# A change to a kernel

A Trainium2 kernel in raw Bass. Each change is traced through the code before it is run; then its result is given, and at the end why.

## The inputs

From the reference program:

~~~python
D_MODEL = 1024
BATCH = 1
SEQ = 512
DEPTH = 1
D_MIX = 1024
POOL_WINDOWS = (2, 4, 8, 16)
POOL_WIDTH = 512
POOL_GROUP = POOL_WIDTH // len(POOL_WINDOWS)
N_HEADS = 8
N_KV_HEADS = 2
HEAD_DIM = 64
ATTN_WIDTH = N_HEADS * HEAD_DIM
KV_WIDTH = N_KV_HEADS * HEAD_DIM
N_IDX_HEADS = 8
IDX_DIM = 64
TOPK_MAX = 256
ROPE_THETA = 10000.0
Q_BLOCK = 128
EPS = 1e-6
SPLITS = (POOL_WIDTH, POOL_WIDTH, ATTN_WIDTH, KV_WIDTH, KV_WIDTH, ATTN_WIDTH,
          N_IDX_HEADS * IDX_DIM, IDX_DIM, N_IDX_HEADS)
D_IN_PROJ = 2888
PLE_DIM = 256
MLA_HEADS = 8
QK_NOPE_DIM = 64
QK_ROPE_DIM = 32
V_HEAD_DIM = 64
Q_LORA_RANK = 384
KV_LORA_RANK = 256
CONV_CHANNELS = 512
CONV_WIDTH = 31
MLA_WIDTH = MLA_HEADS * V_HEAD_DIM
D_MIX_2 = MLA_WIDTH + CONV_CHANNELS
IN_PROJ_DIM = Q_LORA_RANK + KV_LORA_RANK + QK_ROPE_DIM + 2 * CONV_CHANNELS
D_FF = 2816
FFN_CONV_WIDTH = 3
NORM_EPS = 1e-6
_drawn_inputs = setup_inputs
def setup_inputs(seed=0):
    out = dict(first_inputs(seed))
    for name, value in second_inputs(seed + 1).items():
        if name != "x":
            out[name + "_2"] = value
    return out
def setup_inputs(seed=0):
    import zlib
    import numpy as np
    out = dict(_drawn_inputs(seed))
    spreads = {}
    factors = {'b_ada': 4.308,
     'q_norm_w': 6.878,
     'k_norm_w': 7.204,
     'g_q_a_2': 6.939,
     'g_kv_a_2': 3.761,
     'conv_b_2': 32.814,
     'conv_ln_b_2': 55.007,
     'ffn_dw_b_2': 8.0,
     'g_ple_2': 3.846,
     'conv_ln_g_2': 8.0,
     'g_ffn_post_2': 2.74}
    for name, (base, spread) in spreads.items():
        noise = np.random.default_rng([zlib.crc32(name.encode()), seed]).standard_normal(out[name].shape)
        drawn = base * np.exp(spread * noise) if base else spread * noise
        out[name] = __import__('jax').numpy.asarray(drawn.astype(out[name].dtype))
    for name, factor in factors.items():
        out[name] = (out[name] * factor).astype(out[name].dtype)
    return out
~~~

## The kernel

This version passes the check below. Parts that the changes do not touch are left out, as marked.

~~~python
from contextlib import ExitStack
import concourse.bass as bass
import numpy as np
from concourse import mybir
ALU = mybir.AluOpType
ACT = mybir.ActivationFunctionType
F32 = mybir.dt.float32
F32R = mybir.dt.float32r
I32 = mybir.dt.int32
P = 128
T = 512
NT = T // P
D = 1024
KD = D // P
EPS = 1e-6
NEG = -1e30
TAKEN = -3e38
HD = 64
TOPK = min(256, T // 4)
FF = 2816
NJ = FF // P
CW = 31
CP = 32
SCALE1 = HD ** -0.5
SCALE2 = 96 ** -0.5
GATE, VALUE = (0, 1, 10, 11), (2, 3, 12, 13)
DVE_CONV = 3
RAWS = 3
HIS = 3
QORD = (3, 2, 0, 1)
SOFF = {3: 0, 2: 512, 0: 896, 1: 1024}
TOFF = {0: 0, 1: 512, 3: 896, 2: 1024}
QB = (("n", 0), ("n", 1), ("r", 0), ("n", 2), ("n", 3), ("r", 1))
INV2PI = float(np.float32(1 / (2 * np.pi)))
ROUND = 1.5 * 2 ** 23
_c1 = 6.28125
TWOPI = (_c1, float(np.uint32(np.float32(2 * np.pi - _c1).view(np.uint32) & 0xFFFFF000).view(np.float32)))
TWOPI = TWOPI + (float(np.float32(2 * np.pi - TWOPI[0] - TWOPI[1])),)
PI32 = float(np.nextafter(np.float32(np.pi), np.float32(0)))
U0, GP0, Q0, K0, V0, GA0, QI0, KI0, WI0, E1 = 0, 512, 1024, 1536, 1664, 1792, 2304, 2816, 2880, 2888
C_ID, C_R64, C_R32, C_TRI, C_HS, C_ONE, C_FREQ, C_RC, C_COS, C_SIN, C_END = (
    0, 128, 256, 384, 896, 898, 900, 901, 917, 1429, 1941)
VECS = [("c", 8), ("norm_w", 8), ("b_ada", 24), ("pool_scale", 4), ("g_mix_pre_2", 8), ("g_mix_post_2", 8),
# ... lines 44 to 46 left out
NV = sum(n for _, n in VECS)
def stream():
    def cols(c0, c1):
        return np.arange(c0, c1)
    out = [("ada", [("w_ada", k * P, (k + 2) * P, np.concatenate([cols(c, c + 512), cols(D + c, D + c + 512)]))])
           for c in (0, 512) for k in range(0, KD, 2)]
    def w(name, rows, columns):
        out.append(("w", [(name, rows[0], rows[1], columns)]))
# ... lines 55 to 105 left out
def build(nc, a, out):
    ctx = ExitStack()
    with ctx:
        def sb(name, shape, dt=F32):
            return ctx.enter_context(nc.sbuf_tensor(name, shape, dt))
        def sem(name):
            return ctx.enter_context(nc.semaphore(name))
        spot = [(nc.sbuf_base + 63) // 64 * 64]
        def place(name, shape, dt=F32, at=None):
            size = int(np.prod(shape[1:])) * 4
            off = spot[0] if at is None else at
            if at is None:
                spot[0] += (size + 31) // 32 * 32
            return nc.alloc_sbuf_tensor_at(name, shape, dt, offset=off), off
# ... lines 120 to 122 left out
        R, _ = place("R", [P, KD, T])
# ... lines 124 to 129 left out
        M, _ = place("M", [P, 4 * T + 16])
        con, _ = place("con", [P, C_END])
# ... lines 132 to 136 left out
        ps = ctx.enter_context(nc.psum_tensor("ps", [P, 8, 512], F32))
        def av(tile, n=1, w=T, of=A):
            lo = int(tile * T)
            return of[:, lo:lo + n * w].rearrange("p (n w) -> p n w", n=n)
        def ar(tile, n):
            return av(tile, n, of=Ar)
# ... lines 143 to 151 left out
        def col(name, i=0, n=1):
            return vec[:, vat[name] + i:vat[name] + i + n]
# ... lines 154 to 168 left out
        qiT, kid, kiw, sc = av(0, 4), av(4)[:, 0], av(5)[:, 0], av(6, 4)
# ... lines 170 to 196 left out
        p2 = [A[:, at:at + 1280] for at in (int(8.25 * T), int(10.75 * T), int(18.25 * T))]
# ... lines 198 to 220 left out
        W_FFN = len(wchunk) - NJ - 2 * KD - 5
        W_DOWN = W_FFN + NJ
# ... lines 223 to 233 left out
        def takers(order):
            first, done, count = {}, [], {"A": 0, "D": 0}
            for i, (name, e) in enumerate(order):
                first.setdefault(name, i)
                count[e] += 1
                done.append((e, count[e]))
            return first, done
# ... lines 241 to 272 left out
        s_mh, s_ml = sem("s_mh"), sem("s_ml")
# ... lines 274 to 280 left out
        def bank(name, i):
            return (first[name] + i) % 4
        def took(eng, name, i):
            e, v = done_at[first[name] + i]
            eng.wait_ge(s_ev[e], v)
        def abank(name, i=0):
            return 5 + (afirst[name] + i) % 3
        def atook(eng, name, i=0):
            e, v = adone_at[afirst[name] + i]
            eng.wait_ge(s_aev[e], v)
        def filled(eng, name, i):
            eng.wait_ge(s_blk, first[name] + i + 1)
            return ps[:, bank(name, i), :]
        def afilled(eng, name, i=0):
            eng.wait_ge(s_aux, afirst[name] + i + 1)
            return ps[:, abank(name, i), :]
        def used(eng, w):
            if W_DOWN <= w < W_DOWN + 2 * KD and (w - W_DOWN) % 2 == 0:
                eng.wait_ge(s_half, (w - W_DOWN) // 2 + 1)
            else:
                eng.wait_ge(s_blk, chunk_end[w])
        def idx_item(n):
            return n % 12 // 4 + 1, 4 * (n // 12) + n % 4
        def gate_block(i):
            return ("plg", i) if i < 4 else ("plh", i - 4) if i < 8 else ("pli", i - 8)
        def obank(pair):
            return 3 if pair % 2 == 0 else 7
        block = ctx.enter_context(nc.Block())
        @block.sync
        def _(sp):
            sp.dma_start(vec[:, :], a["vecs"]).then_inc(s_vec, 16)
            for i in range(4):
                sp.dma_start(R[:, 2 * i:2 * i + 2, :], a["xT"][2 * i:2 * i + 2].rearrange("k p t -> p k t")) \
                    .then_inc(s_x[i], 16)
                if i == 0:
                    sp.dma_start(con[:, 0:C_COS], a["con"][:, 0:C_COS]).then_inc(s_con, 16)
            for ci, (kind, src, k, n) in enumerate(chunks):
                if ci == 10:
                    sp.dma_start(con[:, C_COS:C_END], a["con"][:, C_COS:C_END]).then_inc(s_trig, 16)
                if ci >= RAWS:
                    if chunks[ci - RAWS][0] == "w":
# ... lines 322 to 343 left out
            def link(ins):
                pc[0] += 1
                ins.then_inc(pch, 1)
                g.wait_ge(pch, pc[0])
# ... lines 348 to 420 left out
        def _(act):
            f = nc.scalar.activation
            ac, hw, sqn, rt = [0], [0], [0], [0]
            def link(ins):
                ac[0] += 1
                ins.then_inc(ach, 1)
                act.wait_ge(ach, ac[0])
            def hi(n=1):
                for _ in range(n):
                    w = hw[0]
                    ci = wchunk[w]
                    act.wait_ge(s_raw[ci % RAWS], landed[ci])
                    if w >= HIS:
                        used(act, w - HIS)
                    k, nn = chunks[ci][2:]
                    f(whi[:, w % HIS, 0:k * nn], raw[:, ci % RAWS, 0:k * nn], ACT.Copy).then_inc(s_hi, 1)
                    hw[0] += 1
            def square(tile, src, signal=None, depth=1):
                if sqn[0] >= depth:
                    act.wait_ge(s_cs, sqn[0] - depth + 1)
                sqn[0] += 1
                return f(tile, src, ACT.Square).then_inc(signal or s_sq, 1)
            def root(n=NT):
                rt[0] += 1
                act.wait_ge(s_v, rt[0])
                f(nrm[:, 1, 0:n], nrm[:, 0, 0:n], ACT.Sqrt).then_inc(s_rt, 1)
# ... lines 447 to 462 left out
            hi(1)
            f(kiw[0:72, :], filled(act, "kiw", 0)[0:72, :], ACT.Copy).then_inc(evA, 1)
            for i in range(2):
                f(qiT[:, i, :], filled(act, "qi", i), ACT.Copy).then_inc(evA, 1)
            hi(1)
            act.wait_ge(s_ki, 1)
            link(f(kid[HD:P, :], kid[0:HD, :], ACT.Copy))
            f(kh, kid, ACT.Copy).then_inc(s_kh, 1)
            def high_qi(i):
                act.wait_ge(s_qi, i + 1)
                for h in (2 * i, 2 * i + 1):
                    b0 = HD * (h % 2)
                    f(qs[b0:b0 + HD, h, :], qiT[b0:b0 + HD, i, :], ACT.Copy).then_inc(s_qsh, 1)
            def relus(n0, n1):
                for n in range(n0, n1):
                    wd = (idx_item(n)[0] + 1) * P
                    src = afilled(act, "idx", n)
                    if n >= 2:
                        act.wait_ge(s_idx, n - 1)
                    f(rl[:, n % 2, 0:wd], src[:, 0:wd], ACT.Relu, scale=HD ** -0.5).then_inc(s_aev["A"], 1)
            def q_out(i):
                src = filled(act, "q", i)
                link(f(qT[:, i, :], src, ACT.Copy, scale=col("q_norm_w")))
                square(gat[:, i, :], src, evA, 99)
# ... lines 487 to 489 left out
            for i in range(2, 4):
                f(qiT[:, i, :], filled(act, "qi", i), ACT.Copy).then_inc(evA, 1)
            hi(1)
            relus(0, 6)
# ... lines 494 to 537 left out
            for h in range(8):
                b0 = HD * (h % 2)
                f(Bh[b0:b0 + HD, h, :], qT[b0:b0 + HD, h // 2, :], ACT.Copy).then_inc(s_qh, 1)
                if h == 3:
                    for i in range(4):
                        atook(act, "pool", i)
                        f(pmh[:, i, :], uT[:, i, :], ACT.Copy).then_inc(s_mh, 1)
            def attention(base, scale_of, p, pT, out_pair, between):
                def evac(h):
                    for b, wd in enumerate((512, 512, 256)):
                        act.wait_ge(s_pt, base * 24 + 3 * h + b + 1)
                        if b == 0 and h >= 2:
                            act.wait_ge(s_pv, base * 8 + h - 1)
                        f(pT[h % 2][:, 512 * b:512 * b + wd], ps[:, b, 0:wd], ACT.Copy).then_inc(s_pc, 1)
                for h in range(8):
                    act.wait_ge(s_nb, base * 8 + h + 1)
                    for qt in QORD:
                        o, w = SOFF[qt], (qt + 1) * P
                        f(p[h % 3][:, o:o + w], p[h % 3][:, o:o + w], ACT.Exp, bias=nb[:, h % 2, qt:qt + 1],
                          scale=scale_of(h, qt), accum_out=sm[:, h % 2, qt:qt + 1]).then_inc(s_exp, 1)
                    if h:
                        evac(h - 1)
                    if h >= 3 and h % 2:
                        out_pair(h // 2 - 1)
                    between(h)
                evac(7)
                out_pair(3)
            def out1(pair):
                act.wait_ge(s_ao, pair + 1)
                f(aoh[:, pair, :], ao, ACT.Copy).then_inc(s_mh, 1)
            attention(0, lambda h, qt: rqs[:, qt, h:h + 1], p1, pT1, out1, lambda h: None)
            act.wait_ge(s_ang, 2)
# ... lines 570 to 579 left out
            def gates(j0):
                for j in (j0, j0 + 1):
                    took(act, "in2", GATE[j])
                    f(gt2[:, j % 2, :], gt2[:, j % 2, :], ACT.Sigmoid).then_inc(s_sg, 1)
# ... lines 584 to 616 left out
            for i in range(4):
                f(v2[:, i, :], filled(act, "v2", i), ACT.Copy).then_inc(evA, 1)
            def out2(pair):
                act.wait_ge(s_pv, 8 + 2 * pair + 2)
                f(Bh[:, pair, :], ps[:, obank(pair), :], ACT.Copy).then_inc(s_mh, 1)
            attention(1, lambda h, qt: SCALE2, p2, pT2, out2, lambda h: hi(h == 2))
            for j in range(4):
# ... lines 624 to 668 left out
            def high3(k):
                act.wait_ge(s_h3, k + 1)
                f(h3h[:, k, :], R[:, k, :], ACT.Copy).then_inc(s_hh, 1)
# ... lines 672 to 690 left out
        def _(pe):
            mm = nc.tensor.matmul
            an, bn = [0], [0]
            def begin(name, i):
                b = first[name] + i
                assert b == bn[0], (name, i, b, bn[0])
                bn[0] += 1
                if b >= 4:
                    e, v = done_at[b - 4]
                    pe.wait_ge(s_ev[e], v)
                return ps[:, b % 4, :]
            def abegin(name, i=0):
                b = afirst[name] + i
                assert b == an[0], (name, i, b, an[0])
                an[0] += 1
                if b >= 3:
                    e, v = adone_at[b - 3]
                    pe.wait_ge(s_aev[e], v)
                return ps[:, 5 + b % 3, :]
            def exact(dst, wh, wl, xh, xl, start, stop):
                mm(dst, wh, xh, start=start, stop=False)
                mm(dst, wh, xl, start=False, stop=False)
                return mm(dst, wl, xh, start=False, stop=stop)
            def weights(w, sel):
                ci = wchunk[w]
                k, n = chunks[ci][2:]
                pe.wait_ge(s_lo, ci + 1)
                h = whi[:, w % HIS, 0:k * n].rearrange("p (k n) -> p k n", k=k)
                lo = wlo[:, ci % RAWS, 0:k * n].rearrange("p (k n) -> p k n", k=k)
                return [(sel(h[:, i, :]), sel(lo[:, i, :])) for i in range(k)]
            def cols_of(c0, c1):
                return lambda v: v[:, c0:c1]
            def product(dst, wts, movers, k0=0, k1=None, start=True, stop=True):
                k1 = len(wts) if k1 is None else k1
                for k in range(k0, k1):
                    xh, xl, wait = movers[k]
                    if wait:
                        pe.wait_ge(*wait)
                    ins = exact(dst, *wts[k], xh, xl, start and k == k0, stop and k == k1 - 1)
                return ins
            def sums(tile, k, n):
                for t in range(NT):
                    ins = mm(ps[:, 4, t:t + 1], tile[:, t * P:(t + 1) * P], ones,
                             start=(k == 0 and t == 0), stop=(k == n - 1), skip_group_check=True)
                return ins
            def spread(name, rcol):
                dst = abegin(name)
                for t in range(NT):
                    ins = nc.tensor.transpose(dst[:, t * P:(t + 1) * P], rcol[:, t:t + 1].to_broadcast([P, P]), ident)
                ins.then_inc(s_aux, 1)
            def kcol(n):
                return keep[:, 8 * n:8 * n + NT]
            sqs = [0]
            def sum_sq(tile, k, n, free=None, via=None):
                if via is None:
                    sqs[0] += 1
                    pe.wait_ge(s_sq, sqs[0])
                else:
                    took(pe, *via)
                if free:
                    pe.wait_ge(*free)
                sums(tile, k, n).then_inc(s_cs, 1)
            pe.wait_ge(s_con, 16)
            for k in range(KD):
                sum_sq(sqx[k % 2], k, KD)
            pe.wait_ge(s_rs, 1)
            spread("n0", kcol(0))
            for g in range(2):
                pe.wait_ge(s_lo, 4 * g + 4)
                dst = abegin("mod", g)
                for c in range(8):
                    ins = mm(dst[:, c:c + 1], acc[:, (8 * g + c) * P:(8 * g + c + 1) * P], ones, start=True, stop=True)
                ins.then_inc(s_aux, 1)
            h1 = [(Bh[:, k, :], Bl[:, k, :], (s_hl, k + 1)) for k in range(KD)]
            w = [0]
            def chunk(names, movers=h1, step=P):
                for n, (name, i) in enumerate(names):
                    product(begin(name, i), weights(w[0], cols_of(n * step, (n + 1) * step)), movers) \
                        .then_inc(s_blk, 1)
                w[0] += 1
            group = [(begin("kiw", 0)[0:72, :], weights(0, cols_of(0, 72))),
                     (begin("qi", 0), weights(1, cols_of(0, P))), (begin("qi", 1), weights(1, cols_of(P, 2 * P)))]
            for k in range(KD):
                for dst, wts in group:
                    ins = product(dst, wts, h1, k, k + 1, start=(k == 0), stop=(k == KD - 1))
                    if k == KD - 1:
                        ins.then_inc(s_blk, 1)
            w[0] = 2
            took(pe, "kiw", 0)
            mm(abegin("kirot")[0:HD, :], rot64[0:HD, 0:HD], kiw[0:HD, :], start=True, stop=True).then_inc(s_aux, 1)
            dst = abegin("wiT")
            for t in range(NT):
                ins = nc.tensor.transpose(dst[:, 8 * t:8 * t + 8], kiw[64:72, t * P:(t + 1) * P], ident[64:72, 64:72])
            ins.then_inc(s_aux, 1)
            def turn(name, i, rot, src, of):
                took(pe, *of)
                mm(abegin(name, i), rot, src, start=True, stop=True).then_inc(s_aux, 1)
            for i in range(2):
                turn("qirot", i, rot64, qiT[:, i, :], ("qi", i))
            chunk([("qi", 2), ("qi", 3)])
            for i in range(2, 4):
                turn("qirot", i, rot64, qiT[:, i, :], ("qi", i))
            def woven(names, n):
                for b, (name, i) in enumerate(names):
                    dst, wts = begin(name, i), weights(w[0], cols_of(b * P, (b + 1) * P))
                    for k in range(KD):
                        ins = product(dst, wts, h1, k, k + 1, start=(k == 0), stop=(k == KD - 1))
                        if k == KD - 1:
                            ins.then_inc(s_blk, 1)
                        if k < 6:
# ... lines 801 to 803 left out
                            pe.wait_ge(s_qs, h + 1)
                            mm(to, qs[:, h, qt * P:wd], kh[:, 0:wd], start=True, stop=False)
                            mm(to, qs[b0:b0 + HD, h, qt * P:wd], kl[b0:b0 + HD, 0:wd], start=False,
                               stop=True).then_inc(s_aux, 1)
                            n += 1
# ... lines 809 to 813 left out
            def head_sums(i, tile, via):
                took(pe, *via)
                for t in range(NT):
                    ins = mm(ps[:, 4, t * 10 + 2 * i:t * 10 + 2 * i + 2], tile[:, t * P:(t + 1) * P],
                             con[:, C_HS:C_HS + 2], start=(i == 0 and t == 0), stop=True, skip_group_check=True)
                return ins
            pe.wait_ge(s_v, 1)
# ... lines 821 to 849 left out
            def pool(i):
                pe.wait_ge(s_pld, i + 1)
                mm(abegin("pool", i), wpt[:, i, :], uT[:, i, :], start=True, stop=True).then_inc(s_aux, 1)
            pool(0)
            chunk([("gp", 2), ("gp", 3)])
            for i in range(1, 4):
                pool(i)
            def attention(base, scores, values, p, pT, pair_free):
                def qk(h):
                    for n, qt in enumerate(QORD):
                        b = (4, 5, 5, 6)[n]
                        if h and n != 2:
                            pe.wait_ge(s_msk, base * 32 + 4 * (h - 1) + (1, 3, 3, 4)[n])
                        o = SOFF[qt] % 512
                        scores(h, qt, ps[:, b, o:o + (qt + 1) * P]).then_inc(s_qk, 1)
                def turn_p(h):
                    pe.wait_ge(s_pn, base * 32 + 4 * h + 4)
                    for b, kts in enumerate(((0,), (1, 3), (2,))):
                        if h:
                            pe.wait_ge(s_pc, base * 24 + 3 * (h - 1) + b + 1)
                        for kt in kts:
                            for qt in range(kt, NT):
                                o = TOFF[kt] % 512 + P * (qt - kt)
                                s = SOFF[qt] + P * kt
                                ins = nc.tensor.transpose(ps[:, b, o:o + P], p[h % 3][:, s:s + P], ident)
                        ins.then_inc(s_pt, 1)
                def pv(h):
                    if h % 2 == 0 and h >= 4:
                        pe.wait_ge(*pair_free(h // 2 - 2))
                    pe.wait_ge(s_pc, base * 24 + 3 * h + 3)
                    for kt in range(NT):
                        ins = mm(ps[HD * (h % 2):HD * (h % 2) + HD, obank(h // 2), P * kt:T], values(h, kt),
                                 pT[h % 2][:, TOFF[kt]:TOFF[kt] + T - P * kt], start=(kt == 0), stop=(kt == NT - 1),
                                 skip_group_check=True)
                    ins.then_inc(s_pv, 1)
                qk(0)
                qk(1)
                for h in range(8):
                    if h < 6:
                        qk(h + 2)
                    if h:
                        pv(h - 1)
                    turn_p(h)
                pv(7)
            def scores1(h, qt, dst):
                b0, n = HD * (h % 2), (qt + 1) * P
                pe.wait_ge(s_ql, 2 + h + 1)
                mm(dst, Bh[:, h, qt * P:n], Bl[:, h // 4, 0:n], start=True, stop=False)
                return mm(dst, Bh[b0:b0 + HD, h, qt * P:n], Bl[b0:b0 + HD, 2 + h // 4, 0:n], start=False, stop=True)
# ... lines 899 to 911 left out
            hg = [(Bh[:, k, :], Bl[:, k, :], (s_hl, 8 + k + 1)) for k in range(KD)]
            product(begin("in2", 0), weights(w[0], cols_of(0, P)), hg).then_inc(s_blk, 1)
            for j in (6, 7):
                sum_sq(sqy[j % 2], j, KD)
            product(begin("in2", 1), weights(w[0], cols_of(P, 2 * P)), hg).then_inc(s_blk, 1)
            w[0] += 1
            pe.wait_ge(s_rs, 3)
# ... lines 919 to 921 left out
            for i in range(2):
                sum_sq(sq2[i % 2], i, 3, (s_v, 3))
            product(begin("in2", 8), weights(w[0], cols_of(0, P)), hg).then_inc(s_blk, 1)
            sum_sq(sq2[0], 2, 3)
            product(begin("in2", 9), weights(w[0], cols_of(32, 160)), hg).then_inc(s_blk, 1)
            w[0] += 1
            sum_sq(sq2[1], 0, 2, (s_v, 4))
            sum_sq(sq2[0], 1, 2)
            product(begin("in2", 10), weights(w[0], cols_of(0, P)), hg).then_inc(s_blk, 1)
            turn("krrot", 0, rot32, kro, ("in2", 9))
            pe.wait_ge(s_rs, 4)
            spread("n3", kcol(3))
            pe.wait_ge(s_rs, 5)
            spread("n4", kcol(4))
            product(begin("in2", 11), weights(w[0], cols_of(P, 2 * P)), hg).then_inc(s_blk, 1)
            w[0] += 1
            chunk([("in2", 12), ("in2", 13)], hg)
# ... lines 939 to 942 left out
            for i in range(4):
                product(begin("kn", i), weights(w[0], cols_of(P * i, P * i + P)), kvn).then_inc(s_blk, 1)
            for i in range(2):
                turn("q2rot", i, rot32, qro[:, i, :], ("qb", 3 * i + 2))
            for t in range(NT):
                wts = weights(w[0], cols_of(512, 1024))
                dst = begin("v2", t)
                for k in range(2):
                    sl = slice(t * P, (t + 1) * P)
                    (wh, wl), (xh, xl, _) = wts[k], kvn[k]
                    mm(dst, xh[:, sl], wh, start=(k == 0), stop=False)
                    mm(dst, xh[:, sl], wl, start=False, stop=False)
                    ins = mm(dst, xl[:, sl], wh, start=False, stop=(k == 1))
                ins.then_inc(s_blk, 1)
            w[0] += 1
            def scores2(h, qt, dst):
                b0, r0 = HD * (h % 2), 32 * (h % 4)
                q0, n = qt * P, (qt + 1) * P
                mm(dst, qno[b0:b0 + HD, h // 2, q0:q0 + P], kno[b0:b0 + HD, h // 2, 0:n], start=True, stop=False)
                return mm(dst, qro[r0:r0 + 32, h // 4, q0:q0 + P], kro[r0:r0 + 32, 0:n], start=False, stop=True,
                          tile_position=(r0, 0))
            for i in range(4):
                took(pe, "v2", i)
            atook(pe, "q2rot", 1)
            pe.wait_ge(s_kr4, 3)
            pe.wait_ge(s_q2, 2)
            attention(1, scores2, lambda h, kt: v2[:, kt, HD * h:HD * h + HD], p2, pT2,
                      lambda pair: (s_ml, 8 + pair + 1))
            mixer2 = [(Bh[:, k, :], Bl[:, k, :], (s_ml, 8 + k + 1)) for k in range(KD)]
            pe.wait_ge(s_ml, 12)
            halves = []
            for i in range(4):
                halves.append((begin("mix", i), weights(w[0] + i // 2, cols_of(P * (i % 2), P * (i % 2) + P))))
                if i == 1:
                    pe.wait_ge(s_v, 5)
                    for j in range(4):
                        if j < DVE_CONV:
                            pe.wait_ge(s_cv, j + 1)
                        else:
                            pe.wait_ge(s_cvp, j - DVE_CONV + 1)
                        ins = sums(cacc[:, j, :], j, 4)
                    ins.then_inc(s_mus, 1)
                if i < 3:
                    product(*halves[i], mixer2, 0, 4, stop=False)
                if i == 1:
                    pe.wait_ge(s_mu, 1)
                    spread("lnm", mu)
            for j in range(4):
                sum_sq(v2[:, j, :], j, 4)
            product(*halves[3], mixer2, 0, 2, stop=False)
            pe.wait_ge(s_rs, 6)
            spread("lnv", kcol(5))
            product(*halves[3], mixer2, 2, 4, start=False, stop=False)
            for i in range(4):
                product(*halves[i], mixer2, 4, 8, start=False).then_inc(s_blk, 1)
                if i >= 2:
                    sum_sq(sq2[i % 2], i - 2, KD, (s_v, 6), via=("mix", i - 2))
# ... lines 1000 to 1008 left out
            h2 = [(Bh[:, k, :], Bl[:, k, :], (s_hl, 21 + k + 1)) for k in range(KD)]
            pair = [(begin("ffn", i), weights(w[0], cols_of(P * i, P * i + P))) for i in range(2)]
            for k in range(KD):
                for i in range(2):
                    ins = product(*pair[i], h2, k, k + 1, start=(k == 0), stop=(k == KD - 1))
                    if k == KD - 1:
                        ins.then_inc(s_blk, 1)
# ... lines 1016 to 1023 left out
            for e in range(KD):
                dst = begin("down", e)
                product(dst, weights(w[0], cols_of(0, P)), ff[0:11], stop=False).then_inc(s_half, 1)
                product(dst, weights(w[0] + 1, cols_of(0, P)), ff[11:22], start=False).then_inc(s_blk, 1)
                w[0] += 2
                if e:
# ... lines 1030 to 1047 left out
            def gate(dst, t, k):
                sl = slice(t * P, (t + 1) * P)
                wh, wl = wts[k]
                mm(dst, h3h[:, k, sl], wh, start=(k == 0), stop=False)
                mm(dst, h3h[:, k, sl], wl, start=False, stop=False)
                return mm(dst, h3l[:, k, sl], wh, start=False, stop=(k == KD - 1))
# ... lines 1054 to 1080 left out
        def _(dve):
# ... lines 1082 to 1084 left out
            def link(ins):
                dc[0] += 1
                ins.then_inc(dch, 1)
                dve.wait_ge(dch, dc[0])
            def lo(n=1):
                for _ in range(n):
                    w = lw[0]
                    ci = wchunk[w]
                    assert ci == ci_at[0], (ci, ci_at[0])
                    dve.wait_ge(s_hi, w + 1)
                    k, m = chunks[ci][2:]
                    src = raw[:, ci % RAWS, 0:k * m]
                    v.tensor_tensor(wlo[:, ci % RAWS, 0:k * m], src, whi[:, w % HIS, 0:k * m].bitcast(F32),
                                    ALU.subtract).then_inc(s_lo, 1)
                    lw[0] += 1
                    ci_at[0] += 1
            def ada(dst, k0, parts, width, cont):
                ci = ci_at[0]
                dve.wait_ge(s_raw[ci % RAWS], landed[ci])
                for i in range(parts):
                    src = raw[:, ci % RAWS, i * width:(i + 1) * width]
                    c = csil[:, k0 + i:k0 + i + 1]
                    if i == 0 and not cont:
                        ins = v.tensor_scalar(dst, src, c, None, ALU.mult)
                    else:
                        ins = v.scalar_tensor_tensor(dst, src, c, dst, ALU.mult, ALU.add)
                    if i < parts - 1:
                        link(ins)
                ins.then_inc(s_lo, 1)
                ci_at[0] += 1
                dve.wait_ge(s_lo, ci_at[0])
            def variance(src, n, count=NT):
                v.tensor_scalar(nrm[:, 0, 0:count], src, 1.0 / n, EPS, ALU.mult, ALU.add).then_inc(s_v, 1)
            def rstd(dst, count=NT):
                nn[0] += 1
                dve.wait_ge(s_rt, nn[0])
                va, ro, r, tt = (nrm[:, i, 0:count] for i in range(4))
                link(v.reciprocal(r, ro))
                link(v.tensor_tensor(tt, r, r, ALU.mult))
                link(v.tensor_tensor(tt, tt, va, ALU.mult))
                link(v.tensor_scalar(tt, tt, -0.5, 1.5, ALU.mult, ALU.add))
                return v.tensor_tensor(dst, r, tt, ALU.mult)
            def norm(summed, count, idx):
                dve.wait_ge(s_cs, summed)
                variance(ps[:, 4, 0:NT], count)
                rstd(keep[:, 8 * idx:8 * idx + NT]).then_inc(s_rs, 1)
            def rope(dst, src, name, i, parts=P, cos=cosT, sin=sinT, tmp=(t1, t2)):
                rot = afilled(dve, name, i)
                link(v.tensor_tensor(tmp[0][0:parts, :], src, cos[0:parts, :], ALU.mult))
                v.tensor_tensor(tmp[1][0:parts, :], rot[0:parts, :], sin[0:parts, :], ALU.mult).then_inc(aevD, 1)
                atook(dve, name, i)
                return v.tensor_tensor(dst, tmp[0][0:parts, :], tmp[1][0:parts, :], ALU.add)
            dve.wait_ge(s_con, 16)
            dve.wait_ge(s_vec, 16)
            dve.wait_ge(s_csil, 1)
            def halves(x):
                return x.rearrange("p (a g c) -> p g a c", a=2, g=2)
            def modulation(g):
                mod = afilled(dve, "mod", g)
                v.tensor_tensor(halves(mtmp)[:, g], mod[:, 0:8].rearrange("p (a c) -> p a c", a=2),
                                halves(col("b_ada", 0, 16))[:, g], ALU.add).then_inc(aevD, 1)
                atook(dve, "mod", g)
                v.scalar_tensor_tensor(mcol[:, 4 * g:4 * g + 4], mtmp[:, 8 + 4 * g:12 + 4 * g], 1.0,
                                       col("norm_w", 4 * g, 4), ALU.add, ALU.mult).then_inc(s_mod, 1)
            def low1(k):
                dve.wait_ge(s_hh, k + 1)
                v.tensor_tensor(Bl[:, k, :], xr[:, k, :], Bh[:, k, :].bitcast(F32), ALU.subtract).then_inc(s_hl, 1)
            for g in range(2):
                for k in range(0, KD, 2):
                    ada(acc[:, g * D:(g + 1) * D], k, 2, D, k > 0)
                    if g == 0 and k == 2:
                        norm(8, D, 0)
                    if g == 1 and k == 2:
                        modulation(0)
                    if g == 1 and k >= 4:
                        low1(k - 4)
                        low1(k - 3)
            modulation(1)
            lo(2)
            for k in range(4, KD):
                low1(k)
            lo(1)
            def gate_ada(g):
                dve.wait_ge(s_gr[g % 2], 16 * (g // 2 + 1))
                if g:
                    dve.wait_ge(s_ga, g)
                for i in range(2):
                    src, c = gbuf[g % 2][:, i * D:(i + 1) * D], csil[:, 2 * g + i:2 * g + i + 1]
                    if g == i == 0:
                        ins = v.tensor_scalar(gacc, src, c, None, ALU.mult)
                    else:
                        ins = v.scalar_tensor_tensor(gacc, src, c, gacc, ALU.mult, ALU.add)
                    if i == 0:
                        link(ins)
                ins.then_inc(s_ga, 1)
            gate_ada(0)
            gate_ada(1)
            dve.wait_ge(s_trig, 16)
            took(dve, "kiw", 0)
            rope(kid[0:HD, :], kiw[0:HD, :], "kirot", 0, HD).then_inc(s_ki, 1)
            v.tensor_scalar(small[:, 48:80], afilled(dve, "wiT")[:, 0:32], 8 ** -0.5, None, ALU.mult).then_inc(aevD, 1)
            atook(dve, "wiT")
            def rope_qi(i):
                took(dve, "qi", i)
                if i:
                    dve.wait_ge(s_qi, i)
                rope(qiT[:, i, :], qiT[:, i, :], "qirot", i).then_inc(s_qi, 1)
            def low_qi(h):
                b0 = HD * (h % 2)
                dve.wait_ge(s_qsh, h + 1)
                v.tensor_tensor(qs[HD - b0:2 * HD - b0, h, :], qiT[b0:b0 + HD, h // 2, :],
                                qs[b0:b0 + HD, h, :].bitcast(F32), ALU.subtract).then_inc(s_qs, 1)
# ... lines 1197 to 1208 left out
            def topk(n):
                for _ in range(n):
                    seen = []
                    for qt in range(1, NT):
# ... lines 1213 to 1215 left out
                        dc[0] += 1
                        seen.append(dc[0])
                    for qt in range(1, NT):
                        s = sc[:, qt, 0:(qt + 1) * P]
# ... lines 1220 to 1229 left out
            for n in range(24):
# ... lines 1231 to 1234 left out
                if h == 0:
                    v.tensor_scalar(dst, r, wcol, None, ALU.mult).then_inc(s_idx, 1)
                else:
                    dve.wait_ge(s_idx, n)
# ... lines 1239 to 1277 left out
            def pooled(g):
                wdw = 2 << g
                S = pp[g % 2][:, CP:CP + T]
                dve.wait_ge(s_pool, g + 1)
                took(dve, "u", g)
                link(v.tensor_tensor(t1[:, 0:wdw], S[:, 0:wdw], con[:, C_RC:C_RC + wdw], ALU.mult))
                link(v.tensor_tensor(uT[:, g, 0:wdw], t1[:, 0:wdw], uT[:, g, 0:wdw], ALU.subtract))
                v.scalar_tensor_tensor(uT[:, g, wdw:T], S[:, wdw:T], 1.0 / wdw, uT[:, g, wdw:T], ALU.mult,
                                       ALU.subtract).then_inc(s_pld, 1)
            def mixed(g):
                dve.wait_ge(s_pld, g + 1)
                m = afilled(dve, "pool", g)
                took(dve, "gp", g)
                v.scalar_tensor_tensor(uT[:, g, :], m, col("pool_scale", g), gp[:, g, :], ALU.mult,
                                       ALU.mult).then_inc(aevD, 1)
# ... lines 1293 to 1306 left out
            def attention(base, mask, negate, p, take_pair, out_pair, between):
                def masked(h):
                    if h >= 3:
                        dve.wait_ge(s_pt, base * 24 + 3 * (h - 2))
                    for n, qt in enumerate(QORD):
                        o, wd = SOFF[qt], (qt + 1) * P
                        dve.wait_ge(s_qk, base * 32 + 4 * h + (1, 3, 3, 4)[n])
                        b = (4, 5, 5, 6)[n]
                        v.tensor_tensor_reduce(out=p[h % 3][:, o:o + wd], in0=ps[:, b, o % 512:o % 512 + wd],
                                               in1=mask(qt), scale=1.0, scalar=-3e38, op0=ALU.add, op1=ALU.max,
                                               accum_out=mx[:, h % 2, qt:qt + 1]).then_inc(s_msk, 1)
                    dve.wait_ge(s_msk, base * 32 + 4 * h + 4)
                    negate(h).then_inc(s_nb, 1)
                def normalised(h):
                    dve.wait_ge(s_exp, base * 32 + 4 * h + 4)
                    link(v.reciprocal(rsm[:, h % 2, :], sm[:, h % 2, :]))
                    for qt in QORD:
                        o, wd = SOFF[qt], (qt + 1) * P
                        s = p[h % 3][:, o:o + wd]
                        v.tensor_scalar(s, s, rsm[:, h % 2, qt:qt + 1], None, ALU.mult).then_inc(s_pn, 1)
                masked(0)
                for h in range(8):
                    if h < 7:
                        masked(h + 1)
                    if h >= 3 and h % 2:
                        take_pair(h // 2 - 1)
                    normalised(h)
                    between(h)
                    if h >= 3 and h % 2:
                        out_pair(h // 2 - 1)
                take_pair(3)
                out_pair(3)
            def negate1(h):
                return v.scalar_tensor_tensor(nb[:, h % 2, :], mx[:, h % 2, :], -1.0, rqs[:, :, h], ALU.mult, ALU.mult)
            def low_q(h):
                b0 = HD * (h % 2)
                dve.wait_ge(s_qh, 2 + h + 1)
                v.tensor_tensor(Bh[HD - b0:2 * HD - b0, h, :], qT[b0:b0 + HD, h // 2, :],
                                Bh[b0:b0 + HD, h, :].bitcast(F32), ALU.subtract).then_inc(s_ql, 1)
            for i in range(2):
                dve.wait_ge(s_qh, i + 1)
                v.tensor_tensor(Bl[:, 2 + i, :], kdup[:, i, :], Bl[:, i, :].bitcast(F32),
                                ALU.subtract).then_inc(s_ql, 1)
            for h in range(3):
                low_q(h)
            def between1(h):
                if h < 5:
                    low_q(h + 3)
                if h < 4:
                    dve.wait_ge(s_mh, h + 1)
                    v.tensor_tensor(pml[:, h, :], uT[:, h, :], pmh[:, h, :].bitcast(F32),
                                    ALU.subtract).then_inc(s_ml, 1)
                lo(h == 2)
            def take1(pair):
                dve.wait_ge(s_pv, 2 * pair + 2)
                if pair:
                    dve.wait_ge(s_ml, 4 + pair)
                v.tensor_tensor(ao, ps[:, obank(pair), :], gat[:, pair, :], ALU.mult).then_inc(s_ao, 1)
            def out1(pair):
                dve.wait_ge(s_mh, 4 + pair + 1)
                v.tensor_tensor(aol[:, pair, :], ao, aoh[:, pair, :].bitcast(F32), ALU.subtract).then_inc(s_ml, 1)
            attention(0, lambda qt: tri if qt == 0 else sc[:, qt, 0:(qt + 1) * P], negate1, p1, take1, out1, between1)
            for k in range(KD):
                v.scalar_tensor_tensor(R[:, k, :], filled(dve, "y", k), gtcol[:, k:k + 1], R[:, k, :], ALU.mult,
# ... lines 1371 to 1379 left out
            def tmul(dst, i, signal):
                v.tensor_tensor(dst, filled(dve, "in2", i), rB, ALU.mult).then_inc(signal, 1)
            cs, tap_at = [0], [0] * 4
            taps = [(j, t) for t in range(10) for j in range(2)]
            taps += [(j, t + (10 if j < 2 else 0)) for t in range(CW) for j in range(DVE_CONV) if j == 2 or t + 10 < CW]
            def conv(n):
                for _ in range(min(n, len(taps) - cs[0])):
                    j, t = taps[cs[0]]
                    src = cpad[:, j, CP - (CW - 1) + t:CP - (CW - 1) + t + T]
                    wcol = col("conv_w_2", t * 4 + j)
                    if t == 0:
                        ins = v.tensor_scalar(cacc[:, j, :], src, wcol, col("conv_b_2", j), ALU.mult, ALU.add)
                    else:
                        dve.wait_ge(dch, tap_at[j])
                        ins = v.scalar_tensor_tensor(cacc[:, j, :], src, wcol, cacc[:, j, :], ALU.mult, ALU.add)
                    if t < CW - 1:
                        ins.then_inc(dch, 1)
                        dc[0] += 1
                        tap_at[j] = dc[0]
                    else:
                        ins.then_inc(s_cv, 1)
                    cs[0] += 1
            dve.wait_ge(s_cpz, 1)
            def gates(j0):
                for j in (j0, j0 + 1):
                    tmul(gt2[:, j % 2, :], GATE[j], evD)
            def gated(j0):
                for j in (j0, j0 + 1):
                    tmul(tmpa, VALUE[j], evD)
                    took(dve, "in2", VALUE[j])
                    dve.wait_ge(s_sg, j + 1)
                    ins = v.tensor_tensor(cpad[:, j, CP:CP + T], tmpa, gt2[:, j % 2, :], ALU.mult)
                    if j < DVE_CONV:
                        link(ins)
                    else:
                        ins.then_inc(s_cp, 1)
                        dve.wait_ge(s_cp, j - DVE_CONV + 1)
# ... lines 1417 to 1419 left out
            lo(1)
            conv(6)
            for i in range(2):
                tmul(qa[:, i, :], 4 + i, evD)
            lo(1)
            conv(8)
            tmul(qa[:, 2, :], 6, evD)
            tmul(kva[:, 0, :], 7, evD)
            lo(1)
            conv(6)
            tmul(kva[:, 1, :], 8, evD)
            tmul(kro, 9, evD)
# ... lines 1432 to 1447 left out
                dve.wait_ge(s_hh, 16 + i + 1)
                v.tensor_tensor(qnl[:, i, :], qa[:, i, :], qnh[:, i, :].bitcast(F32), ALU.subtract).then_inc(s_hl, 1)
            for i in range(2):
                dve.wait_ge(s_hh, 19 + i + 1)
                v.tensor_tensor(kvl[:, i, :], kva[:, i, :], kvh[:, i, :].bitcast(F32), ALU.subtract).then_inc(s_hl, 1)
            lo(1)
            gated(2)
            lo(1)
            conv(2)
            lo(1)
            conv(6)
            for i in range(2):
                took(dve, "qb", 3 * i + 2)
                rope(qro[:, i, :], qro[:, i, :], "q2rot", i, tmp=(s2c, tmpa)).then_inc(s_q2, 1)
                if i == 0:
                    lo(1)
                dve.wait_ge(s_q2, i + 1)
            conv(3)
            def negate2(h):
                return v.tensor_scalar(nb[:, h % 2, :], mx[:, h % 2, :], -SCALE2, None, ALU.mult)
            def out2(pair):
                dve.wait_ge(s_mh, 8 + pair + 1)
                v.tensor_tensor(Bl[:, pair, :], ps[:, obank(pair), :], Bh[:, pair, :].bitcast(F32),
                                ALU.subtract).then_inc(s_ml, 1)
            attention(1, lambda qt: con[:, C_TRI + 384 - P * qt:C_TRI + 512], negate2, p2, lambda pair: None, out2,
                      lambda h: (conv(7), lo(h == 3)))
            conv(len(taps))
            dve.wait_ge(s_mus, 1)
            v.tensor_scalar(mu, ps[:, 4, 0:NT], 1.0 / 512, None, ALU.mult).then_inc(s_mu, 1)
            b = afilled(dve, "lnm")
            for j in range(4):
                v.tensor_tensor(cacc[:, j, :], cacc[:, j, :], b, ALU.subtract).then_inc(s_ln if j < 3 else aevD, 1)
            norm(30, 512, 5)
            b = afilled(dve, "lnv")
            for j in range(4):
                v.tensor_tensor(cacc[:, j, :], cacc[:, j, :], b, ALU.mult).then_inc(s_ln2 if j < 3 else aevD, 1)
            for j in range(4):
                dve.wait_ge(s_mh, 12 + j + 1)
                v.tensor_tensor(Bl[:, 4 + j, :], cacc[:, j, :], Bh[:, 4 + j, :].bitcast(F32),
                                ALU.subtract).then_inc(s_ml, 1)
            lo(3)
            norm(38, D, 6)
            def low2(k):
                dve.wait_ge(s_hh, 21 + k + 1)
                v.scalar_tensor_tensor(Bl[:, k, :], R[:, k, :], col("g_ffn_pre_2", k), Bh[:, k, :].bitcast(F32),
                                       ALU.mult, ALU.subtract).then_inc(s_hl, 1)
            for k in range(KD):
                dve.wait_ge(s_scaled, k + 1)
                v.tensor_tensor(R[:, k, :], R[:, k, :], mix[:, k, :], ALU.add).then_inc(s_h2, 1)
                dve.wait_ge(s_h2, k + 1)
# ... lines 1498 to 1536 left out
            def square_e(i):
                t, hf = i // 2, i % 2
                took(dve, "e", i)
                src = etok[:, t, 512 * hf:512 * hf + 512]
                link(v.tensor_tensor_reduce(out=cosT, in0=src, in1=src, scale=1.0, scalar=0.0, op0=ALU.mult,
                                            op1=ALU.add, accum_out=sse[:, t, hf:hf + 1]))
            for i in range(3):
                square_e(i)
            def low3(k):
                dve.wait_ge(s_hh, 29 + k + 1)
                v.tensor_tensor(h3l[:, k, :], R[:, k, :], h3h[:, k, :].bitcast(F32), ALU.subtract).then_inc(s_hl, 1)
# ... lines 1548 to 1555 left out
            def token_major(hf):
                for t in range(NT):
                    v.tensor_copy(htok[:, t, 512 * hf:512 * hf + 512],
                                  filled(dve, ("h3a", "h3b")[hf], t)).then_inc(evD, 1)
                took(dve, ("h3a", "h3b")[hf], 3)
# ... lines 1561 to 1583 left out
def kernel(**inputs):
# ... lines 1585 to 1601 left out
        pieces.append(np.concatenate(tiles, axis=2).transpose(1, 0, 2).reshape(-1))
# ... lines 1603 to 1609 left out
    args = {name: nc.dram_tensor(f"in_{name}_dram", v.shape, _mybir.dt.from_np(v.dtype), kind="ExternalInput").ap()
            for name, v in arrays.items()}
    out = nc.dram_tensor("out_0_dram", (1, T, D), _mybir.dt.float32, kind="ExternalOutput").ap()
# ... lines 1613 to 1616 left out
~~~

## The check

Each version is built for the chip and then run in the instruction-level simulator with its race detector on. The run must end, and the outputs must be finite and agree with the reference within bounds. A version can fail by a data race, a semaphore race, a deadlock, NaN or inf, wrong values, a read of memory that it has not written, or a refusal by the build. The simulator fills memory that was never written with NaN and refuses most reads of bytes that still belong to an earlier tile.

## Change 1, to the kernel above

~~~diff
--- before.py
+++ after.py
@@ -969,7 +969,6 @@
             attention(1, scores2, lambda h, kt: v2[:, kt, HD * h:HD * h + HD], p2, pT2,
                       lambda pair: (s_ml, 8 + pair + 1))
             mixer2 = [(Bh[:, k, :], Bl[:, k, :], (s_ml, 8 + k + 1)) for k in range(KD)]
-            pe.wait_ge(s_ml, 12)
             halves = []
             for i in range(4):
                 halves.append((begin("mix", i), weights(w[0] + i // 2, cols_of(P * (i % 2), P * (i % 2) + P))))
~~~

### Trace

1. Single hunk: in the PE stream, after `attention(1, ...)` and before the `mix` blocks, `pe.wait_ge(s_ml, 12)` is removed. It touches semaphore s_ml, the `mix` banks (0 to 3, through `begin`), the mixer2 operands Bh/Bl, and output banks 3 and 7 of the attention.

2. Who raises s_ml to 12? `out1` and `between1` supply the first eight. DVE `out2(pair)` adds one each: pair 0 gives 9, pair 1 gives 10, pair 2 gives 11, pair 3 gives 12. Each one reads `ps[:, obank(pair), :]` and writes Bl[:, pair]. obank gives 3, 7, 3, 7.

3. Are the operands still ordered? mixer2 carries `(s_ml, 8 + k + 1)`, and `product` waits before each k. For mix 0: k=0 waits 9, k=1 waits 10, k=2 waits 11, k=3 waits 12. `out2` on DVE waits s_mh first, so Bh is covered as well. No operand is read early.

4. Are the destinations ordered? `begin("mix", i)` waits only for the taker of block b-4. For i=0..3 those are v2 0..3, already waited for by `took(pe, "v2", i)` before the attention. The attention's use of banks 0 to 3 lies outside that scheme.

5. Banks 0, 1, 2 hold transposes, read by ACT `evac`. `pv(7)` waits `s_pc >= 24 + 21 + 3 = 48`, the last evac. PE is past that before mix, so these banks are free.

6. Bank 3 holds pair 2 (heads 4, 5). Its readers are ACT `f(Bh[:, 2, :], ps[:, 3, :])` and DVE `out2(2)`. In ACT's stream at h=7 the order is evac(6), out_pair(2), then evac(7); the ACT queue is strict FIFO, so the ACT read is followed by evac(7), whose s_pc count PE awaits. For DVE at h=7 the order is normalised(7), conv(7), out_pair(2). PE's turn_p(7) needs only s_pn from normalised(7), and pv(7) needs only s_pc. The last `pair_free` wait is at h=6: pair 1, s_ml 10. So nothing makes PE wait for s_ml 11 before mix 0.

7. Which mix block uses bank 3? Any block i >= 1 comes after mix 0's k=3 wait for 12, and is safe. Only mix 0 matters: its k=0 matmul starts after s_ml 9. The order list is left out, so the count has to come from printed names and widths: kiw 1, qi 4, q 4, k 1 (KV_WIDTH 128), v 1 (128 wide, or four 128-column token tiles filling one bank), ga 4, u 4, gp 4, y 8, in2 14 (indices 0 to 13), qb 6, kn 4, v2 4. Sum: 1+4+4+1+1+4+4+4+8+14+6+4+4 = 59, and 59 % 4 = 3. The k and v block counts are inferred, as their lines are left out. With that count mix 0 is in bank 3.

8. Could the weights shield it? `weights(w[0])` waits s_lo for the first mix chunk. DVE's last `lo` before the LN section is `lo(h == 3)` in the attention; the next, `lo(3)`, follows norm(30), which itself needs PE's mix-phase sums. So both chunks of mix 0..3 are split by h=3, long before out2(2). No shield there.

9. The remaining path: PE finishes pv(7) after ten transposes, three ACT copies and four matmuls, while DVE may still have up to seven conv taps and then out2(2). Then mix 0, k=0, start=True, writes bank 3 with s_ml at only 10. The DVE read of `ps[:, 3, :]` is unordered with that write. The PSUM page of the Trainium skill has TensorE-write against VectorE-read on one bank and quadrant as a collision that the chip does not arbitrate.

10. Bank 7 (pair 3): `spread("lnm")` may go to banks 5 to 7, but it follows product mix 0 with its wait for 12. Bank 4 sums also follow it. Both close.

11. Weighing: operands are covered by mixer2's own waits; the destination of mix 0 is not. The removed wait was the only order between DVE's out2(2) read of bank 3 and mix 0's first matmul. The forecast is a data race on PSUM bank 3; the residual doubt is the block count, since with any other bank for mix 0 the change would be harmless.

Verdict before the run: it fails with a data race (chance of passing: 14 in 100).

### Result

The version failed with a data race.

~~~text
PsumBankConflict: PSUM bank conflict (core 0): PE WRITE(ps) and the earlier DVE READ(ps) both use PSUM bank 3, partitions 0-31, and nothing orders them: the earlier instruction is DVE instruction #671 and engine PE is only synchronized with DVE instructions through #663.
Prior Instruction I-8640 : DVE TensorTensor wait:S[s_mh]>=11 out=[dt.float32r@Bl_54_set+1024:[[4096, 128], [1, 512]]] in=[dt.float32@ps_set+1536:[[4096, 128], [1, 512]], dt.float32@Bh_53_set+1024:[[4096, 128], [1, 512]]] op=AluOpType.subtract  update:S[s_ml]++1
Current Instruction I-4155 :  PE Matmult wait:S[s_ml]>=9 out=[dt.float32@ps_set+1536:[[4096, 128], [1, 512]]] in=[dt.float32r@Bh_53_set:[[4096, 128], [1, 512]], dt.float32r@whi_51_set+4096:[[6144, 128], [1, 128]]] start_tensor_calc=True stop_tensor_calc=False tile_size=(128, 128) tile_position=(0, 0) 
~~~

## Trying a fix

Step 9 found this fault. PE's Matmult waits `s_ml` >= 9 and writes bank 3 (`ps_set+1536`), which DVE instruction #671, `out2(2)` waiting `s_mh` >= 11, still reads; PE knows DVE only through #663. A repair can supply `s_ml` >= 11 before mix 0; no later count is needed.

~~~diff
--- before.py
+++ after.py
@@ -970,4 +970,5 @@
                       lambda pair: (s_ml, 8 + pair + 1))
             mixer2 = [(Bh[:, k, :], Bl[:, k, :], (s_ml, 8 + k + 1)) for k in range(KD)]
+            pe.wait_ge(s_ml, 11)
             halves = []
             for i in range(4):
~~~

The eleventh count comes from `out2(2)` itself, which first waits for ACT's copy of the same bank, so both readers precede mix 0. Pair 3 lies in bank 7, and mix 0 still waits for 12 at k=3, before any `spread` or `sums`. No increment is added, and the count is reached without PE. The twelfth increment follows the eleventh in DVE's order, so a semaphore race is unlikely; the left-out lines leave a small doubt. Chance of passing: 95 in 100.

The patched version passed the check.

The run confirms that waiting for `s_ml` 11 orders both bank 3 readers before mix 0; the patched version was not run on a chip. It cures the fault and gives up only the start of k=0 and k=1 below 11; k=0 to 2 can still precede `out2(3)`. "still reads" is too strong: the message calls the read earlier and unordered. "without PE" is false: 11 needs PE's earlier work, such as `pv(5)`, but nothing after the wait.

## Why change 1 failed

The deciding rule is in the message and on the PSUM page of the Trainium skill: a TensorE write and a VectorE read in one bank and quadrant must be ordered. Before the change, `pe.wait_ge(s_ml, 12)` gave that order. A chip can be harmed by a collision, or by the `start=True` write replacing pair 2 before it is read; how often is not run.

The trace in hindsight. Step 6 decided it, with step 7 supplying the bank: no PE wait covers `out2(2)`, and 59 % 4 = 3 puts mix 0 on the same bank. Both hold on a recount of the printed waits and of the block numbers given in step 7. Step 6 is wrong only in saying that `turn_p(7)` needs only `s_pn`: it also waits for `s_pc` 43 to 45, the copies of `evac(6)`, and these do not cover `out2(2)`.

Step 7 rested on left-out lines for the k and v blocks and for the order list. The message settles the bank, since the matmul with `S[s_ml]>=9` writes at `ps_set+1536`, which is 3 * 512. It also confirms the missing order of step 9; in this run the read itself came before the write. Step 10's suspicion of bank 7 was closed in the trace; the patched version, which adds a wait only for 11, supports that.

To carry over. When a wait that looks redundant with the movers' own waits is removed before a matmul group, check the destination bank too. Find the last access to that bank by each other engine, and the wait or chain of waits that proves it done before the group's first write.
